# A change to a kernel

A Trainium2 kernel in Tile. Each change is traced through the code before it is run; then its result is given, and at the end why.

## The inputs

From the reference program:

~~~python
D_MODEL = 1024
BATCH = 1
SEQ = 512
DEPTH = 1
CHUNK = 64
D_MIX = D_MODEL
HEAD_DIM = 64
D_RWKV = D_MIX // 2
D_SB = D_MIX - D_RWKV
H_RWKV = D_RWKV // HEAD_DIM
H_SB = D_SB // HEAD_DIM
DECAY_LORA = 64
ICLR_LORA = 64
GATE_LORA = 128
VRES_LORA = 32
C_RWKV = 3 * D_RWKV + DECAY_LORA + ICLR_LORA + GATE_LORA
C_IN = C_RWKV + 3 * D_SB
SB_BLOCK = 128
N_EXPERTS = 32
TOP_K = 4
D_FF_EXPERT = D_MODEL
SWIGLU_ALPHA = 1.702
SWIGLU_LIMIT = 7.0
MOE_BLOCK = 128
NORM_EPS = 1e-6
GN_EPS = 1e-5 * HEAD_DIM
L2_EPS = 1e-12
CONV_WIDTH_A = D_MODEL // 2
CONV_K = 3
N_HEADS = 8
N_KV_GROUPS = 2
HEADS_PER_GROUP = N_HEADS // N_KV_GROUPS
ATTN_WIDTH = N_HEADS * HEAD_DIM
KV_WIDTH = N_KV_GROUPS * HEAD_DIM
CMP_BLOCK = 32
CMP_STRIDE = 16
SEL_BLOCK = 64
N_SEL = 16
WINDOW = 512
Q_BLOCK = 128
N_NSA_BRANCH = 3
ROPE_THETA = 10000.0
D_FF = 2816
N_MERGE = 2
EPS = 1e-6
NEG = -1e30
FORCE = 1e9
IN_COLS = sum(SPLIT_SIZES)
_drawn_inputs = setup_inputs
def setup_inputs(seed=0):
    out = dict(first_inputs(seed))
    for name, value in second_inputs(seed + 1).items():
        if name != "x":
            out[name + "_2"] = value
    return out
def setup_inputs(seed=0):
    import zlib
    import numpy as np
    out = dict(_drawn_inputs(seed))
    spreads = {}
    factors = {'norm1_g': 4.444,
     'decay_up': 2.854,
     'iclr_a0': 3.349,
     'k_k': 15.176,
     'lnx_w': 29.619,
     'lnx_b': 28.436,
     'q_norm_g': 6.024,
     'k_norm_g': 8.0,
     'sb_out_g': 18.217,
     'router_b': 15.018,
     'exp_b1': 8.0,
     'exp_b2': 25.41,
     'norm1_g_2': 3.165,
     'q_norm_g_2': 34.812,
     'k_norm_g_2': 34.208,
     'cmp_k_pe_2': 23.743,
     'cmp_v_pe_2': 33.072,
     'norm2_g_2': 15.36,
     'ffn_conv_b_2': 22.551,
     'norm2_g': 4.672}
    for name, (base, spread) in spreads.items():
        noise = np.random.default_rng([zlib.crc32(name.encode()), seed]).standard_normal(out[name].shape)
        drawn = base * np.exp(spread * noise) if base else spread * noise
        out[name] = jnp.asarray(drawn.astype(out[name].dtype))
    for name, factor in factors.items():
        out[name] = (out[name] * factor).astype(out[name].dtype)
    return out
~~~

## The kernel

This version passes the check below. Parts that the changes do not touch are left out, as marked.

~~~python
from contextlib import ExitStack
import concourse.bass as bass
import concourse.tile as tile
from concourse import mybir
from concourse._compat import with_exitstack
F32 = mybir.dt.float32
F32R = mybir.dt.float32r
BF = mybir.dt.bfloat16
I32 = mybir.dt.int32
U32 = mybir.dt.uint32
AF = mybir.ActivationFunctionType
OP = mybir.AluOpType
AX = mybir.AxisListType.X
# ... lines 14 to 16 left out
D = 1024
NT = T // 128
KD = D // 128
CH = 64
NCH = T // CH
NE = 32
CAP = 96
# ... lines 24 to 48 left out
MB = dict(xg=1,xt=1,at=1,gl=2,ln=2,ys=1,raw=7,hl=4)
SBN = [1,1,1,1,1,2,2,2]
GB2 = 1
HQ = 1
# ... lines 53 to 57 left out
class Ker:
# ... lines 59 to 61 left out
    def pool(self, es, name, bufs=1, **kw):
        if kw.get("space") is not DRAM:
            kw["reuse_waits"] = "tile"
        return es.enter_context(self.tc.tile_pool(name=name, bufs=bufs, **kw))
    def act(self, out, in_, func, **kw):
        ins = self.nc.scalar.activation(out, in_, func, **kw)
        if func not in (AF.Copy, AF.Identity, AF.Square, AF.Abs):
            if self.tbl is not None:
                self.order(ins, self.tbl)
            self.tblusers.append(ins)
        return ins
# ... lines 73 to 76 left out
    def table(self, name):
# ... lines 78 to 80 left out
        if not self.tblusers and self.tbl is not None:
# ... lines 82 to 85 left out
    def mm3(self, out, l, r, start, stop):
        self.mm(out, l[0], r[0], start, False)
        self.mm(out, l[0], r[1], False, False)
        self.mm(out, l[1], r[0], False, stop)
# ... lines 90 to 217 left out
    def rstd_small(self, pool, ss, inv, shape, log=False, tag=""):
# ... lines 219 to 222 left out
        if log:
            self.act(y, v, AF.Ln)
            self.act(y, y, AF.Exp, scale=-0.5)
# ... lines 226 to 247 left out
    def bcast_row(self, dst, ps, m, q, tag="bc", bufs=1):
        p = ps.tile([128, 512], F32, name=tag, tag=tag, bufs=bufs)
        self.mm(p, self.ones[32 * q:32 * q + 1, :], m[32 * q:32 * q + 1, :])
        self.nc.scalar.copy(dst, p)
    def phase_a(self):
# ... lines 253 to 296 left out
        for k in range(KD):
# ... lines 298 to 300 left out
            self.act(hH[:, k, :], t, AF.Identity, bias=sc[:, k:k + 1], scale=sc[:, 8 + k:9 + k])
# ... lines 302 to 317 left out
        def proj(wc, c, ncol=128):
# ... lines 319 to 321 left out
            for k in range(KD):
                self.mm3(p[:ncol], [t[:, c:c + ncol] for t in wc[k]], (hH[:, k, :], hL[:, k, :]),
                         k == 0, k == KD - 1)
            return p
        def shifted(p, m, dst):
            s = tmp("sh", (128, T + 1))
            nc.gpsimd.memset(s[:, 0:1], 0.0)
            self.act(s[:, 1:T + 1], p, AF.Copy, scale=self.col("mu", m))
            if len(dst.shape) == 3:
                sv = s[:, 0:T].rearrange("p (c t) -> p c t", t=CH)
                pv = p.rearrange("p (c t) -> p c t", t=CH)
            else:
                sv, pv = s[:, 0:T], p
            nc.vector.scalar_tensor_tensor(dst, pv, self.omu[:, m:m + 1], sv, op0=OP.mult, op1=OP.add)
# ... lines 336 to 358 left out
        for h in range(4):
            p = P("mm", 3)
            mm(p, iu[64:128, h * 128:(h + 1) * 128], lo[64:128, :])
            self.act(aT[:, h, :], p, AF.Sigmoid, bias=self.col("iclr_a0", h))
        self.table("natural_log_exp_and_others")
        def prep(h, k, r):
# ... lines 365 to 369 left out
            pv = p.rearrange("p (c t) -> p c t", t=CH)
            self.act(E2[:, :, 1:CH + 1], pv, AF.Exp, scale=-C_DECAY)
            E3 = tmp("E3", (128, NCH, CH), 1)
            self.act(E3, pv, AF.Exp, scale=C_DECAY)
            nc.gpsimd.tensor_copy(lam[:, h, :], E2[:, :, CH])
            sq = tmp("sq", bufs=1)
            self.act(sq, k, AF.Square, scale=self.col("k_k", h))
# ... lines 377 to 381 left out
            self.act(inv, inv, AF.Exp, scale=-0.5)
            v3 = lambda t: t.rearrange("p (c t) -> p c t", t=CH)
            kk = tmp("kk")
            nc.vector.scalar_tensor_tensor(kk, k, self.col("k_k", h), inv, op0=OP.mult, op1=OP.mult)
            nc.vector.tensor_mul(Q1[:, h, :, 1, :], v3(kk), E2[:, :, 0:CH])
            nc.vector.scalar_tensor_tensor(kk, aT[:, h, :], -1.0, kk, op0=OP.mult, op1=OP.mult)
            nc.vector.tensor_mul(Q2[:, h, :, 0, :], v3(kk), E3)
# ... lines 389 to 402 left out
        def headnorm(p, g, dst, pool, ps, tags=("hnq", "hnr", 1)):
# ... lines 404 to 408 left out
            self.act(r, p2, AF.Ln, bias=self.eps6, scale=1.0 / 64)
            self.act(r, r, AF.Exp, scale=-0.5)
            nc.vector.scalar_tensor_tensor(dst, p, g, r, op0=OP.mult, op1=OP.mult)
# ... lines 412 to 418 left out
        for base, g, dst in ((1792, self.qg8, qT), (2304, self.col("k_norm_g"), kT)):
            for h in range(4):
                headnorm(proj(wchunk(base + 128 * h), 0), g, dst[:, h, :], pp, lambda: P("st", 2))
# ... lines 422 to 453 left out
        def norm_heads(h, q):
            n = T // HQ
            cq, ts = slice(NCH // HQ * q, NCH // HQ * (q + 1)), slice(n * q, n * q + n)
# ... lines 457 to 459 left out
            mm(p[:, :n], self.bones, YT[:, h, ts])
            yc = tile_("yc", 2)
            nc.vector.scalar_tensor_tensor(yc, p[:, :n], -1.0 / 64, YT[:, h, ts], op0=OP.mult, op1=OP.add)
# ... lines 463 to 467 left out
            self.act(r, p[:, :n], AF.Ln, bias=self.epsg, scale=1.0 / 64)
            self.act(r, r, AF.Exp, scale=-0.5)
# ... lines 470 to 480 left out
            mm(p[:, :n], gup[:, h * 128:(h + 1) * 128], sgl[:, ts])
            nc.vector.tensor_mul(yc, yc, p[:, :n])
            self.split(yH[:, h, ts], yL[:, h, ts], yc)
        for c in range(NCH):
# ... lines 485 to 517 left out
            if c + 1 < NCH:
# ... lines 519 to 522 left out
                pv = p[:, 0:256].rearrange("p (h t) -> p h t", t=64)
                st = ch.tile([128, 4, 64], F32, name="St", bufs=1)
                if c:
                    nc.vector.tensor_add(st, pv, Sc)
                else:
                    nc.vector.tensor_copy(st, pv)
# ... lines 529 to 569 left out
    def chunk_inverse(self, RE, Q1, Q2, ET, P):
# ... lines 571 to 576 left out
        XV = XA.rearrange("p (c h s) t -> p c s h t", s=2, h=4)
        with self.tc.high_priority():
            for c in range(0, NCH, 2):
                for s_ in range(2):
# ... lines 581 to 585 left out
                    xv, pv = XV[:, c:c + 2, s_], p[0:64].rearrange("p (c h t) -> p c h t", c=2, h=4)
                    if s_:
                        nc.scalar.copy(xv, pv)
                    else:
                        nc.vector.tensor_copy(xv, pv)
# ... lines 591 to 628 left out
    def sb_heads(self, ch, P, qT, kT, V, yH, yL, headnorm):
        nc, mm = self.nc, self.mm
        for h in range(4):
# ... lines 632 to 634 left out
            for i in reversed(range(NT)):
# ... lines 636 to 638 left out
                for s_ in range(2):
# ... lines 640 to 643 left out
                    self.act(e[:, :n], e[:, :n], AF.Exp, scale=-1.0)
                    self.act(e[:, :n], e[:, :n], AF.Ln, bias=1.0)
                    w = ch.tile([128, T], F32, name=f"w{s_}", bufs=2)
                    nc.vector.scalar_tensor_tensor(w[:, :n], p[:, :n], 0.0, e[:, :n], op0=OP.min, op1=OP.subtract)
# ... lines 648 to 674 left out
    def phase_r(self, RY, yH, yL):
# ... lines 676 to 689 left out
        ES = ExitStack()
# ... lines 691 to 750 left out
        def route(i, lg):
# ... lines 752 to 769 left out
            self.act(gt, V8[:, 0:4], AF.Exp, bias=gs[:, 0:1], accum_out=gs[:, 1:2])
# ... lines 771 to 789 left out
        def x1(i, b):
            ts, cs = slice(128 * i, 128 * i + 128), slice(512 * b, 512 * b + 512)
            p = P("o", 3)
            for kk in range(KD):
                w = W[b, kk // 4]
                self.mm3(p, (yH[:, kk, ts], yL[:, kk, ts]), w[kk % 4], kk == 0, kk == KD - 1)
            t = t_.tile([128, 512], F32, name="xt", bufs=RB1)
            nc.vector.tensor_mul(t, p, g1[:, cs])
            nc.vector.tensor_add(x[:, i, cs], x[:, i, cs], t)
        for i in range(NT):
            ts = slice(128 * i, 128 * i + 128)
# ... lines 801 to 815 left out
            nc.gpsimd.dma_start(self.h2d[ts, :], ht)
# ... lines 817 to 837 left out
    def overflow_blocks(self):
        nc = self.nc
        ES = ExitStack()
# ... lines 841 to 899 left out
                src = self.a["exp_w1"][0][e, 512 * kh:512 * kh + 512, 512 * u + D * v:512 * u + D * v + 512]
            else:
                src = self.a["exp_w2"][0][e, 512 * u:512 * u + 512, 512 * v:512 * v + 512]
            two = n % RAW >= self.nraw
            w = self.raw[n] = (self.wp2 if two else self.wp).tile([128, 4, 512], F32, name="wraw", tag="wraw",
                                                                  bufs=RAW - self.nraw if two else self.nraw)
            self.nc.sync.dma_start(w, src.rearrange("(k p) c -> p k c", p=128))
    def wcut(self, n, eng=None):
        self.hl[n] = self.wsplit(self.raw.pop(n), eng)
    def cut(self, n, eng=None):
        if n < len(self.seq):
            if n not in self.hl:
                self.wcut(n, eng)
                self.load(n + RAW)
    def phase_b(self):
        nc, a, mm = self.nc, self.a, self.mm
        C = CAP
        ES, PS = self.WB, ExitStack()
        self.CR = ExitStack()
        self.wp2 = self.pool(ES, "wpb2", side="right")
        bb = self.pool(ES, "bias", side="right")
        b1s = bb.tile([128, 2 * D], F32R, name="b1s")
        b3 = bb.tile([96, D], F32R, name="b3")
        e2 = bb.tile([128, NE], F32R, name="e2")
        bb.tile([128, 24], F32, name="pad")
        for t in (b1s, e2):
            nc.gpsimd.memset(t[64:128].bitcast(F32), 0.0)
        for h in range(2):
            nc.vector.tensor_copy(e2[32 * h:32 * h + 32], self.ident[32 * h:32 * h + 32, 32 * h:32 * h + 32])
        g2 = bb.tile([C, D], F32, name="g2b")
        bp = self.pool(ES, "moe", side="right")
        psum = self.pool(PS, "psb", space=PSUM)
        P = lambda tag, bufs: psum.tile([128, 512], F32, name=tag, tag=tag, bufs=bufs)
        T_ = lambda tag, n=512: bp.tile([C, n], F32, name=tag, tag=tag, bufs=MB[tag])
        braw = {}
        def bias_load():
            for n, (src, c0, tag, w) in enumerate((("exp_b1", 0, "gl", 512), ("exp_b1", D, "gl", 512), ("exp_b1", 512, "ln", 512),
                                                   ("exp_b1", D + 512, "ln", 512), ("exp_b2", 0, "ys", 1024))):
                t = T_(tag, w)
                for h in range(2 if n < 4 else 3):
                    nc.sync.dma_start(t[32 * h:32 * h + 32], a[src][0, :, c0:c0 + w])
                braw[n] = t, b1s[:, c0:c0 + w]
        def bias_split(n):
            t, v = braw.pop(n)
            nc.scalar.copy(v[0:64], t[0:64])
            nc.vector.tensor_sub(v[32:64], t[32:64], v[32:64].bitcast(F32))
        def gate_rows():
            for j in range(2):
                p = P("tr", 2)
                mm(p, self.ones[32 * j + 64:32 * j + 65, :], self.mod[2][32 * j + 64:32 * j + 65, :])
                nc.scalar.copy(g2[:, 512 * j:512 * j + 512], p[:C])
        def gated_bias():
            t, _ = braw.pop(4)
            nc.vector.tensor_mul(t, t, g2)
            nc.scalar.copy(b3, t)
            nc.vector.tensor_sub(b3[32:64], t[32:64], b3[32:64].bitcast(F32))
        def turned_gates():
            gb = X["gb"] = self.wp.tile([96, D + T], F32R, name="gb", tag="wraw", bufs=self.nraw)
            G3 = self.wp.tile([128, 96 * NT], F32, name="G3", tag="wraw", bufs=self.nraw)
            p, GT = P("tr", 2), gb[:, D:]
            nc.gpsimd.tensor_copy(G3.rearrange("p (i r e) -> p i r e", r=3, e=NE), self.G.unsqueeze(2).to_broadcast([128, NT, 3, NE]))
            nc.gpsimd.tensor_copy(gb[:, 0:D], b3)
            for i in range(NT):
                nc.tensor.transpose(p[:96, 128 * i:128 * i + 128], G3[:, 96 * i:96 * i + 96], self.ident)
            nc.scalar.copy(GT, p[:96])
            nc.vector.tensor_sub(GT[64:96], p[64:96], GT[64:96].bitcast(F32))
        self.table("silu_and_others")
        w1, w2 = a["exp_w1"][0], a["exp_w2"][0]
        def gather(e):
            xg = T_("xg", D)
            if e == 0:
                nc.gpsimd.memset(xg, 0.0)
            self.gathered = nc.gpsimd.indirect_dma_start(out=xg, out_offset=None, in_=self.h2d,
                                         in_offset=bass.IndirectOffsetOnAxis(ap=self.tli[:, e:e + 1], axis=0),
                                         bounds_check=T - 1, oob_is_err=False)
            return xg
        def turn(src, b, c0):
            p = P("tr", 2)
            for k in range(4):
                nc.tensor.transpose(p[:, k * C:(k + 1) * C], src[:, c0 + k * 128:c0 + (k + 1) * 128], self.ident[:C, :C])
# ... lines 980 to 989 stand in the diff
            self.act(gl, gl, AF.Silu, scale=1.702)
            ln = T_("ln")
            nc.vector.tensor_scalar(ln, pl[:C], 7.0, -7.0, op0=OP.min, op1=OP.max)
            self.last = nc.vector.scalar_tensor_tensor(ln, ln, 1.0, gl, op0=OP.add, op1=OP.mult)
            return ln
        seq, at_, hl, load, split = self.seq, self.at_, self.hl, self.load, self.cut
        ahead = self.nhl // self.parts - 1
        X = {}
        todo = {}
        def after(n, f):
            todo.setdefault(n, []).append(f)
        def keep(key, f):
            def g():
                X[key] = f()
            return g
        def plan(e):
            b, y0 = at_[(e, 1, 0, 0, 0)], at_[(e, 2, 0, 0, 0)]
            if e + 1 < NE:
                after(b, keep(("xg", e + 1), lambda: gather(e + 1)))
                n = b + XN if e == NE - 2 else b + 6
                for q in range(2):
                    after(n, keep(("tx", e + 1, q), lambda q=q: turn(X["xg", e + 1], q, 512 * q)))
                after(n + 1 if e == NE - 2 else max(min(at_[e + 1, 1, 0, 0, 0], b + 12) - ahead - 1, b + 7),
                      lambda: (X.__setitem__(("xt", e + 1), pair("at" if e == NE - 2 else "xt")),
                               [parts(X["tx", e + 1, q], X["xt", e + 1]) for q in range(2)]))
            steps = LS if e == NE - 1 else L30 if e == NE - 2 else (8, 11, 12, 13, 14)
            after(b + 4, keep(("ln", 0), lambda: swiglu(*X["hid", e, 0])))
            after(b + steps[0], keep(("ln", 1), lambda: swiglu(*X["hid", e, 1])))
            for q in range(2):
                after(b + steps[1 + 2 * q], keep(("t", q), lambda q=q: turn(X["ln", q], q, 0)))
                after(b + steps[2 + 2 * q], lambda q=q: (q or X.__setitem__(("at", e), pair("xt" if e >= NE - 2 else "at")),
                                                         parts(X["t", q], X["at", e], 1 / 1.702)))
            if e < NE - 1:
                after(y0 + (F30 if e == NE - 2 else 4), lambda: finish(e))
            else:
                after(y0 + OH, onehot)
                after(y0 + 2, turned_gates)
                for cb in range(2):
                    after(y0 + LA + cb, lambda cb=cb: last(cb))
        def onehot():
            io, t = T_("gl"), bp.tile([C, 1], F32, name="tlc")
            nc.gpsimd.iota(io, pattern=[[1, T]], base=0, channel_multiplier=0, allow_small_or_imprecise_dtypes=True)
            nc.gpsimd.tensor_copy(t, self.tli[:, NE - 1:NE])
            X["one"] = self.wp.tile([C, T], F32R, name="one", tag="wraw", bufs=self.nraw)
            nc.gpsimd.tensor_scalar(X["one"], io, t, None, op0=OP.is_equal)
        def last(cb):
            if cb == 0:
                X["ys"] = self.wp.tile([C, 4, 512], F32R, name="ysp", tag="wraw", bufs=self.nraw)
            ys = T_("ln")
            weigh(ys, NE - 1, cb)
            self.split(X["ys"][:, cb], X["ys"][:, 2 + cb], ys)
        def weigh(ys, e, cb):
            nc.vector.scalar_tensor_tensor(ys, X["y", e][cb][:C], self.tlg[:, e:e + 1], g2[:, 512 * cb:512 * cb + 512],
                                           op0=OP.mult, op1=OP.mult)
        def finish(e):
            ys = T_("xg" if e == NE - 2 else "ys", D)
            for cb in range(2):
                weigh(ys[:, 512 * cb:512 * cb + 512], e, cb)
            self.add_rows(ys, self.tli[:, e:e + 1])
        def products(n):
            e, layer, u, v, kh = seq[n]
            if layer == 1:
                if u == 0 and v == 0 and kh == 0:
                    plan(e)
                if v == 0 and kh == 0:
                    X["hid", e, u] = [P("hid", 4), P("hid", 4)]
                p, xt, bias = X["hid", e, u][v], X["xt", e], b1s[:, D * v + 512 * u:D * v + 512 * u + 512]
            else:
                if u == 0 and v == 0:
                    X["y", e] = [P("hid", 4) if e >= NE - YH else P("y", 2) for _ in range(2)]
                p, xt, kh, bias = X["y", e][v], X["at", e], u, None
# ... lines 1061 to 1067 stand in the diff
        with self.tc.manual_schedule(engines={ET_.PE, ET_.Activation, ET_.DVE, ET_.SP}):
            for n in range(self.nraw, RAW):
                load(n)
            bias_load()
            for n in range(4):
                after(BS[n], lambda n=n: bias_split(n))
            after(BS[5], gate_rows)
            after(BS[5] + 5, gated_bias)
            X["xg", 0], X["xt", 0] = gather(0), pair("xt")
            for n in range(ahead):
                split(n, nc.gpsimd)
            for q in range(2):
                parts(turn(X["xg", 0], q, 512 * q), X["xt", 0])
            for n in range(len(seq)):
                split(n + ahead)
                products(n)
                if n == SM:
                    for j in range(2):
                        nc.gpsimd.dma_start(self.x[:, 2 * j:2 * j + 2], self.acc[256 * j:256 * j + 256].rearrange("(i p) d -> p i d", p=128),
                                            accum_op=OP.add)
                if n == 30:
                    self.overflow_blocks()
                for f in todo.pop(n, ()):
                    f()
            for n in sorted(todo):
                for f in todo[n]:
                    f()
        self.whl = None
        ES.close()
        self.overflow(P)
        behind = nc.vector.tensor_copy(self.x[0:1, 0, 0:1], self.x[0:1, 0, 0:1])
        hp = self.pool(self.CR, "h2", side="right")
        h = [hp.tile([128, KD, T], F32R, name="hH2"), hp.tile([128, KD, T], F32R, name="hL2")]
        self.table("sqrt_and_others")
        if TS: self.order(self.tbl, self.sig)
        N = ExitStack()
        alt = []
        def Q():
            alt.append(0)
            return P(*TQ[len(alt) % len(TQ)])
        norm = self.norm_T(N, "norm1_g_2", Q, *h)
        if GO: self.order(self.gdma, behind)
        for cb in range(2):
            cs = slice(512 * cb, 512 * cb + 512)
            for i in range(NT):
                p = P("hid", 4)
                mm(p, X["gb"][:, D + 128 * i:D + 128 * i + 128], X["gb"][:, cs], True, False)
                for j in range(2):
                    mm(p, X["one"][:, 128 * i:128 * i + 128], X["ys"][:, 2 * j + cb], False, j == 1)
                self.behind = nc.vector.tensor_add(self.x[:, i, cs], p, self.x[:, i, cs])
                if cb:
                    norm.square(i, i - i % NG, NG)
                    if (i + 1) % NG == 0:
                        norm.rstd(i + 1 - NG, NG)
                        for i2 in range(i + 1 - NG, i + 1):
                            norm.turn(i2)
        N.close()
        PS.close()
        self.RB.close()
        return h
    def add_rows(self, ys, idx):
        self.nc.gpsimd.indirect_dma_start(out=self.acc, out_offset=bass.IndirectOffsetOnAxis(ap=idx, axis=0),
                                          in_=ys, in_offset=None, compute_op=OP.add)
    def overflow(self, P):
        nc, a, mm, tc = self.nc, self.a, self.mm, self.tc
        C = CAP
        ES = ExitStack()
        op_ = self.pool(ES, "ovp", side="left")
        self.order(nc.vector.tensor_copy(self.ovr[:, 256:257], self.novr), self.last)
        n = nc.values_load(self.ovr[0:1, 256:257], min_val=0, max_val=NOV)
        w1, w2 = a["exp_w1"][0], a["exp_w2"][0]
        with tc.For_i(0, n, 1) as b:
            e = nc.values_load(self.ovr[0:1, bass.ds(2 * b, 1)], min_val=0, max_val=NE - 1)
            at = nc.values_load(self.ovr[0:1, bass.ds(2 * b + 1, 1)], min_val=0, max_val=NPL - C)
            ix = op_.tile([C, 2], I32, name="ix")
            nc.sync.dma_start(ix, self.tokl[bass.ds(at, C), bass.ds(e, 1), :].rearrange("s e o -> s (e o)"))
            xg = op_.tile([C, D], F32, name="xg")
            nc.gpsimd.indirect_dma_start(out=xg, out_offset=None, in_=self.h2d,
                                         in_offset=bass.IndirectOffsetOnAxis(ap=ix[:, 0:1], axis=0))
            g2 = op_.tile([128, D], F32, name="g2o")
# ... lines 1148 to 1151 left out
            one = op_.tile([C, T], F32, name="one")
            nc.gpsimd.iota(one, pattern=[[1, T]], base=0, channel_multiplier=0, allow_small_or_imprecise_dtypes=True)
            ixf = op_.tile([C, 1], F32, name="ixf")
            nc.vector.tensor_copy(ixf, ix[:, 0:1])
            nc.vector.tensor_scalar(one, one, ixf, None, op0=OP.is_equal)
            def trans(src, name):
                t = op_.tile([128, KD, C], F32, name=name)
                for k in range(KD):
                    p = P("tr", 2)
                    nc.tensor.transpose(p[:, :C], src[:, k * 128:(k + 1) * 128], self.ident[:C, :C])
                    nc.vector.tensor_copy(t[:, k, :], p[:, :C])
                return t
            b1 = a["exp_b1"][0][bass.ds(e, 1), :]
            def gemm(xt, w, c0, bias=None):
                p = P("hid", 4)
                if bias is not None:
                    bb = op_.tile([1, 512], F32, name="bb", bufs=2)
                    nc.sync.dma_start(bb, bias)
                    mm(p[:C], self.ones[0:1, 0:C], bb, True, False)
                for k in range(KD):
                    wt = op_.tile([128, 512], F32, name="wt", bufs=4)
                    nc.sync.dma_start(wt, w[bass.ds(e, 1), 128 * k:128 * k + 128, c0:c0 + 512].rearrange("o p c -> (o p) c"))
                    mm(p[:C], xt[:, k, :], wt, k == 0 and bias is None, k == KD - 1)
                return p
            xt = trans(xg, "xT")
            ac = op_.tile([C, D], F32, name="ac")
            for hb in range(2):
                c0 = 512 * hb
                av = ac[:, c0:c0 + 512]
                pg = gemm(xt, w1, c0, b1[:, c0:c0 + 512])
                gl = op_.tile([C, 512], F32, name="gl")
                nc.vector.tensor_scalar(gl, pg[:C], 7.0, None, op0=OP.min)
                pl = gemm(xt, w1, D + c0, b1[:, D + c0:D + c0 + 512])
                nc.vector.tensor_scalar(av, pl[:C], 7.0, -7.0, op0=OP.min, op1=OP.max)
                nc.vector.scalar_tensor_tensor(av, av, 1.0, gl, op0=OP.add, op1=OP.mult)
                sg = op_.tile([C, 512], F32, name="sg")
                self.sig = nc.scalar.activation(sg, gl, AF.Sigmoid, scale=1.702)
                nc.vector.tensor_mul(av, av, sg)
            aT = trans(ac, "aT")
            ys = op_.tile([C, D], F32, name="xg")
            for cb in range(2):
                c0 = 512 * cb
                p = gemm(aT, w2, c0)
                nc.vector.scalar_tensor_tensor(ys[:, c0:c0 + 512], p[:C], ix[:, 1:2].bitcast(F32), g2[:C, c0:c0 + 512],
# ... lines 1196 to 1201 left out
    def angles(self):
        nc, a = self.nc, self.a
        ES = ExitStack()
# ... lines 1205 to 1235 left out
    def norm_T(self, es, gain, P, dH, dL):
# ... lines 1237 to 1241 left out
        def square(i, i0=None, n=1):
            if i0 is None or i == i0:
# ... lines 1244 to 1251 left out
        def turn(i):
            x, ts = self.x[:, i, :], slice(128 * i, 128 * i + 128)
            xn = t_.tile([128, D], F32, name="xn", bufs=2)
            nc.vector.scalar_tensor_tensor(xn, x, S[i], g, op0=OP.mult, op1=OP.mult)
            for b in range(2):
# ... lines 1257 to 1259 left out
                pv, ks = p.rearrange("p (k t) -> p k t", t=128), slice(4 * b, 4 * b + 4)
                nc.scalar.copy(dH[:, ks, ts], pv)
                nc.vector.tensor_sub(dL[:, ks, ts], pv, dH[:, ks, ts].bitcast(F32))
# ... lines 1263 to 1268 left out
    def phase_c1(self, hH, hL):
        nc, a, mm = self.nc, self.a, self.mm
        WE, ES = ExitStack(), ExitStack()
# ... lines 1272 to 1276 left out
        bufs = {"pt": 3, "mm": 5}
# ... lines 1278 to 1282 left out
        def projT(c0):
            w = self.wsplit(self.wload(w_in[:, c0:c0 + 128].rearrange("(k p) c -> p k c", p=128), [KD, 128]))
            p = P("mm")
            for k in range(KD):
                self.mm3(p, w[k], (hH[:, k, :], hL[:, k, :]), k == 0, k == KD - 1)
            return p
        def proj_rows(c0, n, nk, use):
            w = [self.wsplit(self.wload(w_in[128 * nk * kq:128 * nk * (kq + 1), c0:c0 + n].rearrange("(k p) c -> p k c", p=128), [nk, n]))
                 for kq in range(KD // nk)]
            for i in range(NT):
                s, p = slice(128 * i, 128 * i + 128), P("mm")
                for k in range(KD):
                    self.mm3(p[:, 0:n], (hH[:, k, s], hL[:, k, s]), w[k // nk][k % nk], k == 0, k == KD - 1)
# ... lines 1296 to 1330 left out
        def rope(src, nh, i, tab, dst):
# ... lines 1332 to 1342 left out
            nc.vector.tensor_sub(dst[..., 0:32], qn[..., 0:32], u[..., 32:64])
            nc.vector.tensor_add(dst[..., 32:64], qn[..., 32:64], u[..., 0:32])
# ... lines 1345 to 1367 left out
        def conv(m, ct, bufs=2):
# ... lines 1369 to 1383 left out
        def compress(br, c0):
# ... lines 1385 to 1396 left out
            pv = raw.rearrange("p i j -> p j i")
            nc.vector.tensor_copy(kw[:, 0:16, 0:31], pv[:, :, 0:31])
            nc.vector.tensor_copy(kw[:, 16:32, 0:31], pv[:, :, 1:32])
# ... lines 1400 to 1410 left out
            self.act(hid, p[:, 0:31], AF.Silu, bias=pb)
# ... lines 1412 to 1455 left out
        bufs = {"pt": 3 - (GF > 0), "po": 1, "mm": 1}
# ... lines 1457 to 1465 left out
        for i in range(NT):
# ... lines 1467 to 1492 left out
            for hh in range(4):
                oc = slice(128 * hh, 128 * hh + 128)
                PTs = {}
                for b, kT_ in ((1, kTs), (2, kTw)):
# ... lines 1497 to 1504 left out
                    for g in range(2):
                        self.act(E[:, g, 0:nk], p[:, g, 0:nk], AF.Exp, bias=st[:, 1, g:g + 1], accum_out=st[:, 2, g:g + 1])
                    nc.vector.reciprocal(st[:, 2], st[:, 2])
                    nc.vector.tensor_mul(st[:, 2], st[:, 2], gv[:, i, hh:8:4, b])
                    for g in range(2):
                        self.act(E[:, g, 0:nk], E[:, g, 0:nk], AF.Copy, scale=st[:, 2, g:g + 1])
# ... lines 1511 to 1521 left out
            pv = po.rearrange("p (h t) -> p h t", t=128)
            nc.scalar.copy(ybH[:, :, qs], pv)
            nc.vector.tensor_sub(ybL[:, :, qs], pv, ybH[:, :, qs].bitcast(F32))
# ... lines 1525 to 1533 left out
        bufs = {"mm": 4}
# ... lines 1535 to 1539 left out
        for m in range(KD):
# ... lines 1541 to 1551 left out
            for j, (yh, yl) in enumerate(((yaH, yaL), (ybH, ybL))):
                p = P("mm")
                for k in range(4):
                    self.mm3(p, w[4 * j + k], (yh[:, k, :], yl[:, k, :]), k == 0, k == 3)
# ... lines 1556 to 1566 left out
    def rows_out(self, psum, wd, H, L, nk, nkc, done):
        nc = self.nc
        np_ = -(-nk // nkc)
        for cb in range(2):
# ... lines 1571 to 1575 left out
            def products(i, j):
                if not j:
                    ps[i] = psum.tile([128, 512], F32, name="ro", tag="ro", bufs=4)
                ts = slice(128 * i, 128 * i + 128)
                for k in range(nkc * j, min(nk, nkc * (j + 1))):
                    self.mm3(ps[i], (H[:, k, ts], L[:, k, ts]), w[j][k % nkc], k == 0, k == nk - 1)
# ... lines 1582 to 1597 left out
    def phase_c2(self, hH, hL):
        nc, a = self.nc, self.a
        ES = ExitStack()
# ... lines 1601 to 1610 left out
        for m in range(NF):
            ps = []
            for j in range(2):
# ... lines 1614 to 1617 left out
                for k in range(KD):
                    self.mm3(p, w[k], (hH[:, k, :], hL[:, k, :]), k == 0, k == KD - 1)
# ... lines 1620 to 1667 left out
~~~

## The check

Each version is built for the chip and then run in the instruction-level simulator with its race detector on. The run must end, and the outputs must be finite and agree with the reference within bounds. A version can fail by a data race, a semaphore race, a deadlock, NaN or inf, wrong values, a read of memory that it has not written, or a refusal by the build. The simulator fills memory that was never written with NaN and refuses most reads of bytes that still belong to an earlier tile. Tile gives a tile its slot at its first write; tiles of one tag take their slots in the order in which the code first writes them, while other ready work may be reordered; a deadlock over slots is found when the kernel is built.

## Change 1, to the kernel above

~~~diff
--- before.py
+++ after.py
@@ -980,10 +980,15 @@
             return p[:, 0:4 * C].rearrange("p (k c) -> p k c", c=C), slice(4 * b, 4 * b + 4)
         def parts(t, dst, scale=1.0):
             pv, ks = t
-            self.act(dst[0][:, ks, :], pv, AF.Copy, scale=scale)
-            nc.vector.scalar_tensor_tensor(dst[1][:, ks, :], pv, scale, dst[0][:, ks, :].bitcast(F32), op0=OP.mult, op1=OP.subtract)
+            self.act(dst[0][:, ks, 0:C], pv, AF.Copy, scale=scale)
+            nc.vector.scalar_tensor_tensor(dst[1][:, ks, 0:C], pv, scale, dst[0][:, ks, 0:C].bitcast(F32), op0=OP.mult, op1=OP.subtract)
         def pair(name):
-            return [bp.tile([128, KD, 128], F32R, name=f"{name}{j}", bufs=MB[name])[:, :, 0:C] for j in range(2)]
+            ts = [bp.tile([128, KD, 128], F32R, name=f"{name}{j}", bufs=MB[name]) for j in range(2)]
+            for t in ts:
+                if name not in X:
+                    nc.gpsimd.memset(t[:, :, C:].bitcast(F32), 0.0)
+            X[name] = True
+            return ts
         def swiglu(pg, pl):
             gl = T_("gl")
             nc.vector.tensor_scalar(gl, pg[:C], 7.0, None, op0=OP.min)
@@ -1061,7 +1066,7 @@
             w = hl.pop(n)
             for k in range(4):
                 kk = 4 * kh + k
-                self.mm3(p[:C], (xt[0][:, kk, :], xt[1][:, kk, :]), w[k], kk == 0, kk == KD - 1 and bias is None)
+                self.mm3(p, (xt[0][:, kk, :], xt[1][:, kk, :]), w[k], kk == 0, kk == KD - 1 and bias is None)
             if kh and bias is not None:
                 mm(p[:C], e2[:, e:e + 1].to_broadcast([128, C]), bias, False, True)
         ET_ = mybir.EngineType
~~~

### Trace

1. The diff, hunk by hunk.
- `parts`: the Copy activation and the `scalar_tensor_tensor` now address `dst[j][:, ks, 0:C]`; the slice moves here from `pair`.
- `pair`: returns whole `[128, KD, 128]` F32R tiles of pool `bp`, names `xt0`, `xt1`, `at0`, `at1`. It adds a GpSimd memset of columns `C:` (96 to 127), issued only when `name not in X`, then sets `X[name] = True`.
- `products`: `mm3` writes `p` (128 partitions of a PSUM tile, tag `hid` or `y`) instead of `p[:C]`, and its stationary operand `xt[j][:, kk, :]` is 128 columns wide instead of 96. The bias matmul keeps `p[:C]`.

2. `parts`. With `C = CAP = 96`, `pv` is `p[:, 0:384]` viewed as `[128, 4, 96]`, and `dst[0][:, ks, 0:C]` is `[128, 4, 96]` with `ks = slice(4*b, 4*b+4)`. The old view `[:, :, 0:C]` followed by `[:, ks, :]` named the same elements. Two calls, q = 0 and 1, cover k = 0 to 7, columns 0 to 95. Columns 96 to 127 are never written by `parts`.

3. Space. The tile shape `[128, KD, 128]` and `bufs=MB[name]` are the same on both sides of the diff, 8 × 128 × 4 = 4096 bytes per partition per tile. The PSUM tiles were already `[128, 512]` F32, one bank each. Nothing grows.

4. Legality of the memset. `t[:, :, C:].bitcast(F32)` is an SBUF operand, partitions from dim 0, start offset 96 × 4 = 384 bytes, a multiple of the element size. GpSimd writes SBUF, not PSUM. Its GpSimd neighbours are the memset of `xg`, the indirect DMA of `gather(0)` and `split(n, nc.gpsimd)`; none touches `xt0` or `xt1`. Whether the builder accepts an F32-typed write feeding an F32R matmul operand is something the Trainium skill does not say; the verdict does not rest on it.

5. The guard. Is `X` bound when `pair` first runs? `X = {}` is assigned before the `manual_schedule` block, where the first call stands: `X["xg", 0], X["xt", 0] = gather(0), pair("xt")`. Do the string keys collide? Existing keys are tuples such as `("xt", e)` and the strings `"gb"`, `"one"`, `"ys"`. `"xt"` and `"at"` are new keys, so the guard is true exactly once per name for the whole phase.

6. Calls of `pair`, run by hand from `plan(e)` with NE = 32, `MB` giving `xt=1`, `at=1`.
- Prologue: `pair("xt")`, `"xt"` not in `X`, memsets issued on `xt0`, `xt1`. These are the tiles of `X["xt", 0]`.
- `plan(0)`: the lambda sets `X["xt", 1] = pair("xt")`. `"xt"` is now in `X`: new tiles, no memset.
- `plan(0)`, q = 0: `X["at", 0] = pair("at")`, first use of the name, memsets issued.
- `plan(1)`: `X["xt", 2]` and `X["at", 1]`, new tiles, no memset.
- Middle, e = 15: `X["xt", 16]`, `X["at", 15]`, no memset.
- e = 30: `X["xt", 31] = pair("at")`, `X["at", 30] = pair("xt")`; e = 31: `X["at", 31] = pair("xt")`. No memset.
Of 64 calls, two write the padding.

7. Who writes columns 96 to 127 of `X["xt", 1]`? Each `bp.tile(...)` call makes a new tile. With one slot per name, the second `xt0` takes the slot of the first at its first write, the activation in `parts`, which covers `[:, 0:4, 0:96]`. After both `parts` calls, bytes 384 to 511 of each 512-byte k row have not been written under the new tile. They hold the zeros written under the tile of expert 0.

8. Who reads them? In `products` for e = 1, layer 1, u = v = kh = 0: `xt = X["xt", 1]`, and at k = 0 `mm3` issues `self.mm(out, l[0], r[0], start, False)` with `l[0] = xt[0][:, 0, :]`, shape `[128, 128]`. Columns 96 to 127 are inside that access pattern. Does any line close the gap? The only writer of those columns is the memset, and `if name not in X` skips it. Physically the zeros would survive, since the slot is the same and no later write reaches those columns, but the simulator refuses most reads of bytes that still belong to an earlier tile. This read is such a read, on every schedule, because it depends on which instructions exist and not on their timing.

9. Is anything met earlier, during expert 0? `X["xt", 0]` and `X["at", 0]` are fully written: memset on 96 to 127, `parts` on 0 to 95. Tile records the memset as a write to the tile that the matmul reads and generates the semaphore. The memset is now the first write, so it takes the slot; both are first tiles of their names, so no earlier tile of the name must be released. GpSimd is not among the engines of `manual_schedule`; how the scheduler places it there is not printed.

10. PSUM accumulation with 128 partitions. At kk = 0 the first matmul of `mm3` has `start` true. The Trainium skill, PSUM — Partial Sum Buffer, states that such a matmul clears the written-bits of the whole bank on the 32-partition quadrants it writes, here all four, and that later matmuls add where the bit is set. The 24 matmuls over kk = 0 to 7 write all 128 partitions × 512 columns, so the bits are set everywhere. The bias matmul on `p[:C]` covers partitions 0 to 95, three whole quadrants, with start false, and adds. Partitions 96 to 127 receive zero times the weights. The stop flag of layer 1 sits on the narrower bias matmul; the same page states that the last flag has no observable effect on the chip.

11. Readers of `p`. `swiglu` reads `pg[:C]` and `pl[:C]`; `weigh` reads `X["y", e][cb][:C]`. The extra rows are never read, and values on rows 0 to 95 are unchanged. Each `P` tile is its own bank, so the fourth quadrant belongs to no other live tile. The definition of `mm` is left out.

12. Weighing. Expert 0 has fully written operands and correct sums (steps 9 to 11). No new space, bank sharing or slot cycle appears in the printed lines. The certain fault is that of steps 7 and 8: the first layer-1 matmul of expert 1 reads columns 96 to 127 of the second `xt0` tile, which only the earlier tile in that slot wrote. A refusal at build would come sooner, but no printed line shows one. The forecast is a stop at that read, as a read of another tile's data.

Verdict before the run: it reads memory that it has not written, or goes out of bounds (chance of passing: 4 in 100).

### Result

The version read memory that it had not written, or went out of bounds.

~~~text
RuntimeError: Attempt to read data for sbuf tensor xt0_4685 (id: 752) accessed memory that's potentially conflicting with
  - xt0_4445 (line 986, id: 702)
~~~

## Trying a fix

Steps 7 and 8 found it: `xt0_4685` (id 752) is a later tile read over padding still held by `xt0_4445` (id 702), both allocated at line 986, the `tile` call in `pair`. Each new tile needs its own zeros, for `at` too, so the guard must go.

~~~diff
--- before.py
+++ after.py
@@ -986,7 +986,5 @@
             ts = [bp.tile([128, KD, 128], F32R, name=f"{name}{j}", bufs=MB[name]) for j in range(2)]
             for t in ts:
-                if name not in X:
-                    nc.gpsimd.memset(t[:, :, C:].bitcast(F32), 0.0)
-            X[name] = True
+                nc.gpsimd.memset(t[:, :, C:].bitcast(F32), 0.0)
             return ts
         def swiglu(pg, pl):
~~~

All 64 calls of `pair` now zero columns 96 to 127 of both tiles, and `parts` fills the rest, so every 128-column operand is fully written. Space is unchanged. The memsets rise from 4 to 128 and become first writes, each waiting for the old tile's readers on GpSimd, beside gathers and row additions. A slot deadlock there, or a later fault in the wide layer 2 sums, is the remaining risk; the code order makes both unlikely. Chance of passing: 87 in 100.

The patched version passed the check.

The run confirms that zeros under each new tile cure the fault for the check; it was not run on a chip. The patch keeps the 128-column operands and gives up clearing once per name. "each waiting for the old tile's readers" is false for the first memset of each of `xt0`, `xt1`, `at0` and `at1`, which have no old tile. "the guard must go" holds only while `pair` makes a new tile per call.

## Why change 1 failed

The deciding rule comes from the message and the check: the simulator refuses most reads of bytes that still belong to an earlier tile, this matmul operand's among them. Before the change the view `[:, :, 0:C]` kept every read inside what `parts` wrote.

On a chip (not run) the code points to no harm: the padding columns feed only the last 32 partitions of `p`, and the printed readers `swiglu` and `weigh` take `[:C]`.

On a chip. Only the checker objects to this; by the code and the pages no harm to the result on a chip follows (not run).

The trace in hindsight. Steps 7 and 8 decided it and hold. The count in step 6 holds too: 1 + 31 + 32 = 64 calls, two of them with memsets. The runs settle the doubts of steps 4 and 9 for the build and the simulator: the F32-typed memset was accepted and scheduled, and the patched version, which issues it for every tile, passes. Steps 10 and 11 rested on left-out lines: the definition of `mm` is not printed. The trace named no second fault, and the run showed none.

To carry over. When a change widens an operand to padding columns that are cleared only once, check whether each call still makes a new tile: the simulator refuses most reads of padding that was not written under the same tile that the read names, even where the slot is the same.
